# A change to a kernel

A Trainium2 kernel in raw Bass. Each change is traced through the code before it is run; then its result is given, and at the end why.

## The inputs

From the reference program:

~~~python
D_MODEL = 1024
BATCH = 1
SEQ = 256
DEPTH = 2
HEAD_DIM = 64
MLA_HEADS = 6
MLA_NOPE = 64
MLA_ROPE = 32
MLA_V = 64
MLA_Q_RANK = 256
MLA_KV_RANK = 128
ROPE_THETA = 10000.0
MLA_Q_BLOCK = 128
MOBA_HEADS = 6
MOBA_BLOCK = 256
MOBA_TOPK = 3
MOBA_Q_CHUNK = 32
DIL_PATTERNS = ((128, 1), (512, 4), (2048, 16))
DIL_GROUP_HEADS = 4
DIL_HEADS = DIL_GROUP_HEADS * len(DIL_PATTERNS)
N_ALIBI = DIL_HEADS + MOBA_HEADS
N_BRANCHES = 3
D_FF = 2816
NORM_EPS = 1e-6
NEG_INF = -1e30
MLA_IN = MLA_Q_RANK + MLA_KV_RANK + MLA_ROPE
MOBA_IN = 3 * MOBA_HEADS * HEAD_DIM
DIL_IN = 3 * DIL_HEADS * HEAD_DIM
GATE_IN = N_BRANCHES * D_MODEL
IN_COLS = MLA_IN + MOBA_IN + DIL_IN + GATE_IN
MLA_OUT = MLA_HEADS * MLA_V
MOBA_OUT = MOBA_HEADS * HEAD_DIM
DIL_OUT = DIL_GROUP_HEADS * HEAD_DIM
D_MIX = D_MODEL
FOX_HEADS = D_MIX // (4 * HEAD_DIM)
FOX_WIDTH = FOX_HEADS * HEAD_DIM
CONV_CH = D_MIX // 4
CONV_TAPS = 31
NSA_HEADS = D_MIX // (2 * HEAD_DIM)
NSA_WIDTH = NSA_HEADS * HEAD_DIM
def setup_inputs(seed=0):
    out = dict(first_inputs(seed))
    for name, value in second_inputs(seed + 1).items():
        if name != "x":
            out[name + "_2"] = value
    return out
def setup_inputs(seed=0):
    import zlib
    import numpy as np
    out = dict(_drawn_inputs(seed))
    spreads = {}
    factors = {'ffn1_norm': 7.964,
     'mix_norm': 8.0,
     'q_norm': 8.0,
     'kv_norm': 8.0,
     'ffn2_norm': 8.0,
     'final_norm': 5.236,
     'norm_g_2': 5.225,
     'conv_b_2': 5.202,
     'conv_ln_g_2': 8.0,
     'conv_ln_b_2': 8.0,
     'cmp_pe_k_2': 8.0,
     'cmp_pe_v_2': 3.525,
     'final_g_2': 2.736}
    for name, (base, spread) in spreads.items():
        noise = np.random.default_rng([zlib.crc32(name.encode()), seed]).standard_normal(out[name].shape)
        drawn = base * np.exp(spread * noise) if base else spread * noise
        out[name] = jnp.asarray(drawn.astype(out[name].dtype))
    for name, factor in factors.items():
        out[name] = (out[name] * factor).astype(out[name].dtype)
    return out
~~~

## The kernel

This version passes the check below. Parts that the changes do not touch are left out, as marked.

~~~python
from contextlib import ExitStack
import itertools
import math
import numpy as np
import concourse.bass as bass
from concourse import mybir
F = mybir.dt.float32
FR = mybir.dt.float32r
ALU = mybir.AluOpType
ACT = mybir.ActivationFunctionType
AX = mybir.AxisListType.X
DEPTH = 2
FF_T = 22
# ... lines 14 to 20 stand in the diff
NEG = -1e31
QM, KM, VM = 416, 800, 1184
QD, KD, VD = 1568, 2336, 3104
GT = 3872
FQ, FK, FV, FFG, FG = 0, 256, 512, 768, 772
GA, GB, CG = 1028, 1284, 1540
NQ, NKC, NVC, NKS, NVS, NKW, NVW, NGL, NG = 1796, 2308, 2436, 2564, 2692, 2820, 2948, 3076, 3100
# ... lines 28 to 31 left out
def weight_plan():
# ... lines 33 to 43 left out
    for l in range(DEPTH):
# ... lines 45 to 63 left out
    for l in range(DEPTH):
# ... lines 65 to 76 left out
            cols("col2", "w_in_2", l, 8, c)
        rows("fg", "w_in_2", l, range(8), [(FG, 256)], 4)
        for c in [CG, CG + 128]:
            cols("col2", "w_in_2", l, 8, c)
        rows("ng", "w_in_2", l, range(8), [(NG, 512)], 2)
        rows("out", "w_out_2", l, OUT2[0:2], [(0, 1024)], 1)
        rows("pw", "conv_pw_2", l, range(2), [(0, 256)], 2)
# ... lines 84 to 93 stand in the diff
class Engine:
    def __init__(self, sem):
        self.sem, self.count, self.todo, self.seen = sem, 0, [], {}
    def wait(self, *tokens):
        for tok in tokens:
            if tok is None:
                continue
# ... lines 101 to 118 left out
class Ring:
    given = itertools.count(1)
    def __init__(self, items, at=None, free=None, age=None):
        self.items = list(items)
        self.at = list(range(len(self.items))) if at is None else at
        self.free = [None] * len(self.items) if free is None else free
        self.age = [0] * len(self.items) if age is None else age
    def take(self):
        i = min((n for n in self.at if self.free[n] != "taken"), key=lambda n: self.age[n])
        tok, self.free[i] = self.free[i], "taken"
        return i, self.items[i], tok
    def give(self, i, tok):
        self.free[i], self.age[i] = tok, next(Ring.given)
def weave(side, steps, main, main_steps):
    owed, n = 0.0, main_steps / steps
    for weight in side:
        owed += n * (1 if weight is None else weight)
        while owed >= 1:
            owed -= 1
            next(main, None)
    for _ in main:
        pass
def between(gen, other, every):
    for n, w in enumerate(gen):
# ... lines 143 to 146 left out
def pause(n):
    for _ in range(n):
        yield
def until(ready):
    while not ready():
        yield
def drain(gen):
    for _ in gen:
        pass
def build(nc, W, gains, qkg, cst, tab1, tab2, x_in, out, widths, tags):
    ctx = ExitStack()
    with ctx:
        made = {}
        def sb(name, shape, dt=F, c=ctx):
            made[name] = made.get(name, -1) + 1
            return c.enter_context(nc.sbuf_tensor(f"{name}_{made[name]}", shape, dt))
        sem = lambda name: ctx.enter_context(nc.semaphore(name))
        x = sb("x", [128, 2, 1024])
        hh = sb("hh", [128, 8, 256], FR)
        hl = sb("hl", [128, 8, 256], FR)
# ... lines 167 to 173 stand in the diff
        half = sb("half", [128, 4])
        stat = sb("stat", [128, 256])
        mean1 = sb("mean1", [128, 128])
        rsb = sb("rsb", [128, 256])
        idr = sb("idr", [128, 128], FR)
        hide = sb("hide", [128, 128], FR)
        banks = [ctx.enter_context(nc.psum_tensor(f"bank{i}", [128, 512], F)) for i in range(8)]
        ident = kc[:, K_ID:K_ID + 128]
        causal = kc[:, K_CAUSAL:K_CAUSAL + 256]
        xn = wk[:, 0:2048].rearrange("p (t n) -> p t n", t=2)
        pe, act, dve, pool, sp = (Engine(sem(n)) for n in ("s_pe", "s_act", "s_dve", "s_pool", "s_sp"))
        s_raw = [sem(f"s_raw{i}") for i in range(NRAW)]
        s_misc = [sem(f"s_misc{i}") for i in range(6)]
        dma_count = {}
        def load(dst, src, s, *tokens):
            sp.wait(*tokens)
            sp.todo.append(lambda e: e.dma_start(dst, src).then_inc(s, 16))
            dma_count[id(s)] = dma_count.get(id(s), 0) + 16
            return s, dma_count[id(s)]
        bank_free, bank_age = [None] * 8, [0] * 8
        MM, SB, TB, OB, WB, M2, O2, EB, S1, TT, XB = (
            Ring(banks, at, bank_free, bank_age)
            for at in ([0, 1, 2], [3, 4], [5, 6], [7], [0, 1, 2, 3, 4, 7], [0, 1], [7, 2], [0, 1, 4, 2, 7],
                       [3], [5], [6]))
        class Stream:
            def __init__(self):
                self.at = self.split = self.asked = 0
                self.landed, self.parts, self.done_tok, self.raw_free = {}, {}, {}, {}
                self.owed, self.also = [], {}
            def fetch(self, first=NRAW):
                while self.asked < min(len(widths), first) or (
                        self.asked < len(widths) and self.asked - NRAW in self.raw_free):
                    c = self.asked
                    self.asked += 1
                    for f in self.also.pop(c, []):
                        f()
                    i = c % NRAW
                    self.landed[c] = load(raw[i][:, 0:widths[c]], W[c, :, 0:widths[c]], s_raw[i],
                                          self.raw_free.get(c - NRAW))
            def prepare(self, low=None):
                c = self.split
                self.split += 1
                if tags[c] in WHOLE:
                    self.parts[c] = self.landed[c]
                    return
                r, i, w = raw[c % NRAW], c % NSPLIT, widths[c]
                free = self.done_tok.get(c - NSPLIT)
                high = act.op(lambda e: e.activation(whi[i][:, 0:w], r[:, 0:w], ACT.Copy),
                              self.landed[c], free)
                if tags[c] in POOL_LOW and c % 3 == 0:
                    low = pool
                def later():
                    tok = (low or dve).op(lambda e: e.tensor_tensor(wlo[i][:, 0:w], r[:, 0:w],
                                                                    whi[i][:, 0:w].bitcast(F), ALU.subtract),
                                          self.landed[c], high, free)
                    self.parts[c] = [high, tok]
                    self.raw_free[c] = [high, tok]
                    self.fetch()
                self.owed.append(later)
            def lows(self):
# ... lines 234 to 240 stand in the diff
            def next(self, tag):
                c = self.at
# ... lines 243 to 249 stand in the diff
                    self.lows()
                if tag in WHOLE:
                    return c, raw[c % NRAW], None, self.parts[c]
                i = c % NSPLIT
                return c, whi[i], wlo[i], self.parts[c]
            def done(self, c, tok):
                self.done_tok[c] = tok
# ... lines 257 to 259 left out
        st = Stream()
# ... lines 261 to 267 left out
        def tr(dst, src, *tokens, mark=False):
            n = src.shape[0]
            idn = kc[0:n, K_ID:K_ID + n]
            return pe.op(lambda e: e.transpose(dst, src, idn), *tokens, mark=mark)
        def a_copy(dst, src, *tokens):
            return act.op(lambda e: e.activation(dst, src, ACT.Copy), *tokens)
        def a_scaled(dst, src, rs, *tokens):
            return act.op(lambda e: e.activation(dst, src, ACT.Copy, scale=rs), *tokens)
        def v_scaled(dst, src, rs, *tokens):
            return dve.op(lambda e: e.tensor_scalar(dst, src, rs, None, ALU.mult), *tokens)
        def v_copy(dst, src, *tokens):
            return dve.op(lambda e: e.tensor_copy(dst, src), *tokens)
        def a_fn(dst, src, f, *tokens, **kw):
            return act.op(lambda e: e.activation(dst, src, f, **kw), *tokens)
        def tt(eng, dst, a, b, o, *tokens):
            return eng.op(lambda e: e.tensor_tensor(dst, a, b, o), *tokens)
        def ts(eng, dst, a, s1, s2, o1, o2, *tokens):
            if s2 is None:
                return eng.op(lambda e: e.tensor_scalar(dst, a, s1, None, o1), *tokens)
            return eng.op(lambda e: e.tensor_scalar(dst, a, s1, s2, o1, o2), *tokens)
        def stt(dst, a, s, b, o1, o2, *tokens):
            return dve.op(lambda e: e.scalar_tensor_tensor(out=dst, in0=a, scalar=s, in1=b, op0=o1, op1=o2),
                          *tokens)
        def parts_of(hi, lo, src, *tokens):
            h = a_copy(hi, src, *tokens)
            return h, tt(dve, lo, src, hi.bitcast(F), ALU.subtract, h, *tokens)
# ... lines 294 to 297 left out
        def row_group(tag, nk, per, w, a, a_ready, take, hold=1, norm=None, ring=None, fine=False):
# ... lines 299 to 301 left out
            while k < nk:
                held = []
# ... lines 304 to 306 left out
                for t in range(2):
                    for n_, (k0, n, (c, ch, cl, ready)) in enumerate(held):
                        if t == 0 and norm and n_ == hold - 1:
                            norm.second(1)
# ... lines 311 to 317 left out
                        if t == 1:
                            st.done(c, tok)
                            if len(held) > 1:
                                st.ahead(1)
                    if k >= nk:
                        ring.give(got[t][0], take(t, got[t][1], tok))
                    if t == 0:
                        st.lows()
# ... lines 326 to 329 left out
        def col_tile(tag, dst, nk, a, a_ready, *tokens):
            c, ch, cl, ready = st.next(tag)
            for k in range(nk):
# ... lines 333 to 335 left out
                if k == nk // 2 - 1:
                    st.lows()
                    yield None
            st.done(c, tok)
            yield tok
        def col_pair(tag, a, a_ready, take, ring=None):
            ring = ring or MM
            i, bank, free = ring.take()
            for n in range(2):
                for tok in col_tile(tag, bank[:, n * 256:(n + 1) * 256], 8, a, a_ready, free):
                    if tok is None or n == 0:
                        yield
            ring.give(i, take(bank, tok))
            yield
        x_tok = [[None, None], [None, None]]
        def out_rows(tag, nk, a, a_ready, scale, after, order=None, ring=None):
# ... lines 352 to 358 stand in the diff
                for n in range(2):
                    _, bank, free = got[2 * t + n]
                    tok = mm3(bank[:, :], lhs(k, t),
                              (ch[:, n * 512:(n + 1) * 512], cl[:, n * 512:(n + 1) * 512]),
                              at == 0, at == nk - 1, ready, a_ready[k][t] if isinstance(a_ready[k], dict) else a_ready[k], free,
                              mark=(n == 1))
                return tok
            def add(t, tok):
                by, by_tok = scale(t)
                for n in range(2):
                    i, bank, _ = got[2 * t + n]
                    xs = x[:, t, n * 512:(n + 1) * 512]
                    x_tok[t][n] = stt(xs, bank[:, :], by, xs, ALU.mult, ALU.add, tok, by_tok, x_tok[t][n])
                    ring.give(i, x_tok[t][n])
                    after.first(t, n)
            for k in range(nk - held):
                ck = st.next(tag)
                block(0, k, ck)
                st.lows()
                st.done(ck[0], block(1, k, ck))
                yield
            cks = [st.next(tag) for _ in range(held)]
            for n, ck in enumerate(cks):
                tok = block(0, nk - held + n, ck)
                if n == 2:
                    yield
            add(0, tok)
            for n, ck in enumerate(cks):
                tok = block(1, nk - held + n, ck)
                st.done(ck[0], tok)
                if n == 1:
                    after.second(0)
# ... lines 391 to 404 stand in the diff
                hs = slice(h * 512, (h + 1) * 512)
                a = a_fn(scratch[:, t, hs], src[:, t, hs], ACT.Square, *tokens, accum_out=ss[h])
            v = tt(pool, ss[0], ss[0], ss[1], ALU.add, a)
            return a, ss[0], v
        def inverse_root(dst, v, *tokens):
            a = ts(pool, v, v, 1.0 / 1024, EPS, ALU.mult, ALU.add, *tokens)
            return tt(pool, dst, v, half[:, 0:1], ALU.pow, a)
        class Norm:
            count = 0
            xn_free = [None, None]
# ... lines 415 to 421 stand in the diff
                return stat[:, self.col(t) + 2:self.col(t) + 3]
# ... lines 423 to 459 stand in the diff
                    r = inverse_root(self.rs(t), ss, v)
                    r = tt(pool, self.rs(t), self.rs(t), s1[1], ALU.mult, r, r1)
# ... lines 462 to 467 stand in the diff
                    x_tok[t] = [d, d]
            def spread(self):
                i, bank, free = TB.take()
                for t in range(2):
                    tok = tr(bank[:, t * 128:(t + 1) * 128], self.rs(t).broadcast_to([128, 128]), self.rs_tok[t], free,
                             rsb_free[0], mark=(t == 1))
                d = v_copy(rsb[:, :], bank[:, 0:256], tok, rsb_free[0])
                TB.give(i, d)
                return d
        rsb_free = [None]
        class Last:
            def __init__(self):
# ... lines 480 to 486 stand in the diff
                     accum_out=stat[:, col + h:col + h + 1])
                if h == 0:
                    return
                a = act.sem, act.count
                v, rs = stat[:, col:col + 1], stat[:, col + 2:col + 3]
                b = tt(dve, v, v, stat[:, col + 1:col + 2], ALU.add, a)
                b = ts(dve, v, v, 1.0 / 1024, EPS, ALU.mult, ALU.add, b)
# ... lines 494 to 500 stand in the diff
        def h_last():
            return pe.sem, pe.count
        def ffn(norm, after):
            with ExitStack() as c:
                gh = sb("gh", [128, FF_T, 256], FR, c)
                gl = sb("gl", [128, FF_T, 256], FR, c)
                low_tok = [[] for _ in range(FF_T)]
                rows = wk[:, 2048:3072].rearrange("p (t n) -> p t n", t=2)
                silu, both, turned_tok = [None, None], [None, None], [region[0], region[0]]
                def turn_rows(k0, m):
                    for t in range(2):
                        i, bank, free = TB.take()
                        for k in range(m):
                            tok = tr(bank[:, k * 128:(k + 1) * 128], rows[:, t, k * 128:(k + 1) * 128], both[t], free,
                                     mark=(k == m - 1))
                        turned_tok[t] = tok
                        tsl = slice(t * 128, (t + 1) * 128)
                        _, low = parts_of(gh[:, k0:k0 + m, tsl], gl[:, k0:k0 + m, tsl],
                                          bank[:, 0:m * 128].rearrange("p (k n) -> p k n", k=m), tok, region[0])
                        TB.give(i, low)
                        for k in range(k0, k0 + m):
                            low_tok[k].append(low)
                later = None
                for n, (c0, w) in enumerate(FF_GROUPS):
                    def take_gate(t, bank, tok, w=w):
                        silu[t] = a_fn(rows[:, t, 0:w], bank[:, 0:w], ACT.Silu, tok, turned_tok[t], norm.rs_tok[t],
                                       scale=norm.rs(t))
# ... lines 528 to 531 left out
                    gate = row_group("gate", 8, CH // w, w, (hh, hl), norm.ready, take_gate, 1 if n else 4,
# ... lines 533 to 537 left out
                    drain(row_group("up", 8, CH // w, w, (hh, hl), norm.ready, take_up, ring=WB))
                    later = (c0 // 128, w // 128)
                down = out_rows("down", FF_T, (gh, gl), low_tok, lambda t: (norm.rs_half(t), norm.rs_tok[t]), after)
# ... lines 541 to 546 left out
        class Att:
# ... lines 548 to 555 left out
            def scores(self, u):
# ... lines 557 to 559 left out
                at = 0
# ... lines 561 to 578 left out
                u["exp"] = a_fn(buf[:, 0:at], buf[:, 0:at], ACT.Exp, nm, u["den_free"], scale=-1.0, bias=last,
                                accum_out=u["den"])
                u["n"] = at // 128
            def turn(self, u):
                u["pslot"], pt, pfree = self.p.take()
                u["pt"] = pt
                u["got"] = []
                for g in range(0, u["n"], 4):
                    m = min(4, u["n"] - g)
                    i, bank, free = TB.take()
                    for k in range(m):
                        tok = tr(bank[:, k * 128:(k + 1) * 128], u["buf"][:, (g + k) * 128:(g + k + 1) * 128],
                                 u["exp"], free, mark=(k == m - 1))
                    self.n += 1
                    f = v_copy if self.n % 2 else a_copy
                    d = f(pt[:, g * 128:(g + m) * 128], bank[:, 0:m * 128], tok, pfree)
                    TB.give(i, d)
                    u["got"].append(d)
                self.s.give(u["slot"], tok)
# ... lines 598 to 629 left out
        def mixer1(norm, l, after):
            with ExitStack() as c:
# ... lines 632 to 643 left out
                a1 = sb("a1", [128, 2, 416], F, c2)
# ... lines 645 to 657 left out
                for t in range(2):
                    for n, (c0, w) in enumerate(((0, 256), (256, 128))):
                        q = (t * 2 + n) * 3
                        ss, v, rs = (sts[:, q + i:q + i + 1] for i in range(3))
# ... lines 662 to 683 left out
                for t in range(2):
# ... lines 685 to 688 left out
                    _, low = parts_of(ch_[:, :, t * 128:(t + 1) * 128], cl_[:, :, t * 128:(t + 1) * 128],
# ... lines 690 to 756 left out
                        def take(bank, tok, n=n):
                            qk_tok[n] = tt(dve, qk[:, 2 * n:2 * n + 2, :],
                                           bank[:, :].rearrange("p (a b) -> p a b", a=2), rsb2, ALU.mult,
                                           tok, base, rsb_tok)
                            rsb_free[0] = qk_tok[n]
                            return qk_tok[n]
# ... lines 763 to 775 left out
                def group(size, kt0, den_tok, den):
# ... lines 777 to 780 left out
                    def finish(bank, tok, later, t=None):
# ... lines 782 to 787 left out
                        def turn():
                            i, tb, free = TB.take()
                            for k in range(nt):
                                tk = tr(tb[:, k * 128:(k + 1) * 128], aT[:, slot, k * 128:(k + 1) * 128], d, free,
                                        mark=(k == nt - 1))
                            aT_free[slot] = tk
                            tsl = slice(g["t"] * 128, (g["t"] + 1) * 128)
                            _, low = parts_of(bh[:, kt0:kt0 + nt, tsl], bl[:, kt0:kt0 + nt, tsl],
                                              tb[:, 0:w].rearrange("p (k n) -> p k n", k=nt), tk, freed)
                            TB.give(i, low)
                            br_ready[kt0 // 3].append(low)
# ... lines 799 to 802 left out
                col = [16]
# ... lines 804 to 856 left out
                        def take(t, bank, tok, n=n):
                            gate_tok[t, n] = (a_scaled if t else v_scaled)(
                                gates[:, t, n // 2, (n % 2) * 512:(n % 2) * 512 + 512], bank[:, :], norm.rs(t), tok,
                                freed, norm.rs_tok[t])
                            return gate_tok[t, n]
# ... lines 862 to 868 left out
                def sigmoids(hf):
                    hs = slice(hf * 512, hf * 512 + 512)
# ... lines 871 to 873 left out
                def gated(hf, b, t, bank, tok):
                    hs = slice(hf * 512, hf * 512 + 512)
# ... lines 876 to 884 left out
                def turn_merged(hf, toks_):
                    lows = []
                    for t in range(2):
# ... lines 888 to 893 left out
                        _, low = parts_of(hh[:, hf * 4:hf * 4 + 4, tsl], hl[:, hf * 4:hf * 4 + 4, tsl],
# ... lines 895 to 957 left out
        def mixer2_tiles():
            base = region[0]
            new = lambda name, shape, dt=F: sb(name, shape, dt)
            T = {
# ... lines 962 to 986 left out
        def mixer2(norm, l, after, T):
# ... lines 988 to 996 left out
            def pair_parts(high, low, src, *tokens):
                hi = []
# ... lines 999 to 1001 left out
                for g in range(2):
                    p = slice(64 * g, 64 * g + 64)
                    lo = tt(dve, low[p, :, g, :], src[p], high[p, :, g, :].bitcast(F), ALU.subtract, hi[g], *tokens)
# ... lines 1005 to 1099 left out
            def decay():
# ... lines 1101 to 1122 left out
                s1 = ts(pool, ch32, ch32, mk(0), 1.0, ALU.mult, ALU.mult, list(cp))
# ... lines 1124 to 1156 left out
            def tiles():
# ... lines 1158 to 1170 left out
                for kv in range(2):
                    for q in range(4):
                        c_, wr, _, ready = st.next("cmp")
# ... lines 1174 to 1203 left out
            def conv_out():
# ... lines 1205 to 1211 left out
                _, ylow = parts_of(ysh[:, :, :], ysl[:, :, :], cv[:, :, 1, :], d, base)
# ... lines 1213 to 1227 left out
                _, low = parts_of(ysh[:, :, :], ysl[:, :, :], tmp, d)
# ... lines 1229 to 1287 left out
            def scores(u):
# ... lines 1289 to 1294 left out
                mm(dst[:, :, n - 128:n], idr[:, :], hide2, False, False, idr_tok)
                for z, (a, b) in enumerate(rest):
# ... lines 1297 to 1301 left out
                for q in range(2):
                    d = u["den"][q]
                    u["exp"] = a_fn(buf[:, q * n:(q + 1) * n], bank[:, q * n:(q + 1) * n], ACT.Exp, least, tok, sfree,
                                    base, scale=-1.0, bias=nm[:, q:q + 1], accum_out=sm[:, d:d + 1])
                u["group"]["last"]["exp"] = u["exp"]
                ring.give(i, u["exp"])
            turned_n, late = [0], [False]
            def turn(u):
                m = 2 * (u["t"] + 1)
                u["pi"], pt, pfree = pring.take()
                u["pt"] = pt
                i, bank, free = TT.take()
                for k in range(m):
                    tok = tr(bank[:, k * 128:(k + 1) * 128], u["buf"][:, k * 128:(k + 1) * 128], u["exp"], free,
                             mark=(k == m - 1))
                turned_n[0] += 1
                f = v_copy if turned_n[0] % 3 == 0 else a_copy
                u["got"] = f(pt[:, 0:m * 128], bank[:, 0:m * 128], tok, pfree)
                TT.give(i, u["got"])
                sring.give(u["i"], tok)
            def values(u):
# ... lines 1323 to 1326 left out
                for q in range(2):
                    for k in range(n):
                        tok = mm(bank[:, u["col"][q]:u["col"][q] + 64],
                                 u["pt"][:, (q * n + k) * 128:(q * n + k + 1) * 128], u["v"][q][k], k == 0, k == n - 1,
                                 u["got"], free, u["v_ready"], mark=(q == 1 and k == n - 1))
                pring.give(u["pi"], tok)
                toks["v_read"] = tok
                g["left"] -= 1
                if not g["left"]:
                    O2.give(i, g["finish"](bank, tok))
            kct = []
            def compressed():
# ... lines 1339 to 1354 stand in the diff
                        tok = tr(bank[:, (2 * kv + k) * 30:(2 * kv + k + 1) * 30],
                                 hidr[:, kv, k * 128:(k + 1) * 128], toks["gelu"], free, mark=(kv == 1 and k == 1))
                hid_tok = v_scaled(hid[:, :, :], bank[:, 0:120].rearrange("p (a b) -> p a b", a=2), 0.5, tok, base)
                XB.give(i, hid_tok)
                yield from pause(3)
                i, bank, free = XB.take()
                for kv in range(2):
                    w2 = par[:, (PW_W2K, PW_W2V)[kv]:(PW_W2K, PW_W2V)[kv] + 128].rearrange("p (k d) -> p k d", k=2)
                    for g in range(2):
                        for k in range(2):
                            tok = mm(bank[0:15, kv * 128 + g * 64:kv * 128 + (g + 1) * 64],
                                     hid[:, kv, k * 30 + g * 15:k * 30 + (g + 1) * 15], w2[:, k, :],
                                     k == 0, k == 1, hid_tok, free, tab2_tok, mark=(kv == 1 and g == 1 and k == 1))
                d = v_copy(kcv[:, :, :], bank[0:15, 0:256].rearrange("p (a b) -> p a b", a=2), tok, base)
                XB.give(i, d)
                yield from pause(2)
                kc3 = kcv[:, 0, :].rearrange("p (g d) -> p g d", g=2)
                cc = kc[0:15, K_COSC:K_COSC + 8].unsqueeze(1).broadcast_to([15, 2, 8])
                sc = kc[0:15, K_SINC:K_SINC + 8].unsqueeze(1).broadcast_to([15, 2, 8])
# ... lines 1374 to 1377 left out
                r1 = tt(pool, v1, mt[0], mt[1], ALU.subtract, r)
                r2 = tt(pool, v2, mt[2], mt[3], ALU.add, r, r1)
                yield from pause(3)
                i, bank, free = XB.take()
                tok = tr(bank[:, 0:15], kcv[:, 0, :], r2, free, mark=True)
                kct.extend(pair_parts(kch[:, :, 0:15].unsqueeze(1), kcl[:, :, 0:15].unsqueeze(1),
                                      bank[:, 0:15].unsqueeze(1), tok, zero, base))
                XB.give(i, kct[1])
                yield from pause(3)
                i, bank, free = XB.take()
                tok = mm(bank[0:120, 0:128], rep, kcv[:, 1, :], True, True, d, free, mark=True)
                for g in range(2):
                    vb = tt(dve, vbd[:, 4 * g:4 * g + 4, :],
                            bank[0:120, g * 64:(g + 1) * 64].unsqueeze(1).broadcast_to([120, 4, 64]),
                            bd[:, 4 * g:4 * g + 4, :], ALU.mult, tok, base)
                XB.give(i, vb)
                yield from pause(3)
# ... lines 1395 to 1440 left out
            def layer_norm():
# ... lines 1442 to 1457 left out
                va, rs = sm[:, 388:390], sm[:, 390:392]
# ... lines 1459 to 1473 left out
            def nsa_out(t):
# ... lines 1475 to 1484 left out
                _, low = parts_of(qTh[:, :, tsl], qTl[:, :, tsl], bank[:, :].rearrange("p (k n) -> p k n", k=4), tok,
# ... lines 1486 to 1489 left out
            def fox_out():
                lows = []
# ... lines 1492 to 1502 left out
                _, low = parts_of(fqh[:, :, :], fql[:, :, :], bank[:, :].rearrange("p (k n) -> p k n", k=2), tok, read)
# ... lines 1504 to 1531 left out
            def tick():
                owed[0] += 22 / 54
                while owed[0] >= 1 and main_left[0]:
# ... lines 1535 to 1546 left out
            for i in range(n + 3):
# ... lines 1548 to 1552 left out
                if 0 <= i - 2 < n:
                    turn(at_pair[i - 2])
# ... lines 1555 to 1559 left out
            Norm.xn_free = [toks["v_read"]] * 2
            next(finale)
            drain(main)
            while blocks:
# ... lines 1564 to 1567 left out
                    next(ending)
            for z in sides:
                drain(z)
            mixed[4:8] = [nsa_low] * 4
            next(ending)
            drain(finale)
            yield from ending
# ... lines 1575 to 1602 stand in the diff
            if l == 0:
                for n in range(6):
                    ts_ = slice(n * T1_COLS // 6, (n + 1) * T1_COLS // 6)
                    def piece(ts_=ts_):
                        tab_at[0] = load(tab[:, ts_], tab1[:, ts_], s_misc[5])
                    st.also[20 + 7 * n] = [piece]
            run_phase(ffn(cur, nxt))
            tab_tok = tab_at[0]
# ... lines 1611 to 1620 stand in the diff
                for n in range(3):
                    ts_ = slice(n * T2_COLS // 3, (n + 1) * T2_COLS // 3)
# ... lines 1623 to 1639 stand in the diff
        block = ctx.enter_context(nc.Block())
        @block.sync
        def _(e):
            sp.run(e)
        @block.gpsimd
        def _(e):
            pool.run(e)
        @block.scalar
        def _(e):
            act.run(e)
        @block.vector
        def _(e):
            dve.run(e)
        @block.tensor
        def _(e):
# ... lines 1655 to 1657 left out
def constants():
    f = np.float32
    kc = np.zeros((128, K_END), f)
    kc[:, K_ID:K_ID + 128] = np.eye(128)
    q = np.arange(128)[:, None]
    k = np.arange(256)[None, :]
    dist = 128 + q - k
    kc[:, K_CAUSAL:K_CAUSAL + 256] = np.where(dist >= 0, 0, NEG)
    pos = np.arange(256, dtype=f)
    def rot(theta, n, pos):
        inv = f(theta) ** (-np.arange(0, n, 2, dtype=f) / f(n))
        ang = pos[:, None] * inv[None, :]
        return np.cos(ang), np.sin(ang)
    def by_tile(a):
        return a.reshape(2, 128, -1).transpose(1, 0, 2).reshape(128, -1)
    for (c, s), tab in (((K_COS, K_SIN), rot(10000.0, 32, pos)), ((K_COS2, K_SIN2), rot(500000.0, 16, pos))):
        for at, a in zip((c, s), tab):
            a = by_tile(a)
            kc[:, at:at + a.shape[1]] = a
    end = np.arange(15) * 16 + 31
    tq = np.arange(256)[:, None]
    kc[:, K_CM:K_CM + 30] = by_tile(np.where(end[None, :] <= tq, 0, -1e30).astype(f))
    kc[:, K_RV:K_RV + 2] = by_tile((tq >= 31).astype(f))
    cos, sin = rot(500000.0, 16, end.astype(f))
    kc[0:15, K_COSC:K_COSC + 8] = cos
    kc[0:15, K_SINC:K_SINC + 8] = sin
    for h in range(4):
        j = h // 2
        for n, sign in ((0, -1), (1, 1)):
            kc[8 * n + h, K_FM + 0] = sign
            kc[8 * n + 4 + h, K_FM + 1] = sign
        kc[[h, 4 + h], K_FM + 2 + 2 * j] = 1
        kc[[8 + h, 12 + h], K_FM + 3 + 2 * j] = 1
        kc[[8 + h, 12 + h], K_FM + 6 + 2 * h] = 1
        kc[[h, 4 + h], K_FM + 7 + 2 * h] = 1
    slopes = f(2.0) ** (f(-8.0) * np.arange(1, 19, dtype=f) / f(18))
    t1 = np.zeros((128, 18, 256), f)
    for h in range(4):
        for g, (ok, _) in enumerate(((dist <= 128, 1), (dist % 4 == 0, 4), (dist % 16 == 0, 16))):
            t1[:, h * 3 + g] = np.where((dist >= 0) & ok, -8 * slopes[g * 4 + h] * dist, NEG)
    for h in range(6):
        t1[:, 12 + h] = np.where(dist >= 0, -8 * slopes[12 + h] * dist, NEG)
    t2 = np.zeros((128, T2_PAR), f)
# ... lines 1701 to 1706 left out
    return kc, t1.reshape(128, -1), t2
def params(inp, l):
    p = np.zeros((128, PW_COLS), np.float32)
    p[:, PW_TAPS:PW_TAPS + 62] = inp["conv_w_2"][l].reshape(31, 2, 128).transpose(2, 1, 0).reshape(128, 62)
    for at, name in ((PW_B, "conv_b_2"), (PW_G, "conv_ln_g_2"), (PW_LB, "conv_ln_b_2")):
        p[:, at:at + 2] = inp[name][l].reshape(2, 128).T
    for at, name in ((PW_PEK, "cmp_pe_k_2"), (PW_PEV, "cmp_pe_v_2")):
        p[:, at:at + 16] = inp[name][l].reshape(16, 128).T
    for at, name in ((PW_W2K, "cmp_k_w2_2"), (PW_W2V, "cmp_v_w2_2")):
        p[:, at:at + 128] = inp[name][l].reshape(2, 128, 64).transpose(1, 0, 2).reshape(128, 128)
    p[:, PW_FB:PW_FB + 4] = inp["fox_b_2"][l][None, :]
    return p
def kernel(**inputs):
    import concourse.bacc as bacc
    from concourse.bass_utils import run_bass_kernel_spmd
    inp = {k: np.asarray(v) for k, v in inputs.items()}
    plan = weight_plan()
    widths = [sum(p[4] for p in pieces) for _, pieces in plan]
    W = np.zeros((len(plan), 128, CH), np.float32)
    for c, (_, pieces) in enumerate(plan):
        at = 0
# ... lines 1728 to 1737 stand in the diff
        "x_in": inp["x"][0],
    }
    arrays = {k: np.ascontiguousarray(v) for k, v in arrays.items()}
    nc = bacc.Bacc("TRN2", target_bir_lowering=False, num_devices=1)
    aps = {k: nc.dram_tensor(k, v.shape, F, kind="ExternalInput").ap() for k, v in arrays.items()}
    out = nc.dram_tensor("out", (256, 1024), F, kind="ExternalOutput").ap()
    build(nc, **aps, out=out, widths=widths, tags=[t for t, _ in plan])
    r = run_bass_kernel_spmd(nc, [arrays], core_ids=[0])
    return r.results[0]["out"].reshape(1, 256, 1024)
~~~

## The check

Each version is built for the chip and then run in the instruction-level simulator with its race detector on. The run must end, and the outputs must be finite and agree with the reference within bounds. A version can fail by a data race, a semaphore race, a deadlock, NaN or inf, wrong values, a read of memory that it has not written, or a refusal by the build. The simulator fills memory that was never written with NaN and refuses most reads of bytes that still belong to an earlier tile.

## Change 1, to the kernel above

~~~diff
--- before.py
+++ after.py
@@ -14,7 +14,8 @@
 FF_GROUPS = [(0, 512), (512, 512), (1024, 512), (1536, 512), (2048, 512), (2560, 256)]
 CH = 1024
 NRAW = 4
-NSPLIT = 4
+NSPLIT = 5
+HELD = 4
 WHOLE = ("cmp",)
 EPS = 1e-6
 BIG = 3e38
@@ -84,10 +85,10 @@
         rows("out", "w_out_2", l, OUT2[2:], [(0, 1024)], 1)
     return plan
 GAINS = ([(n, l) for l in range(DEPTH) for n in ("ffn1_norm", "mix_norm", "ffn2_norm")]
-         + [("final_norm", None), ("norm_g_2", 0), ("norm_g_2", 1), ("final_g_2", None)])
-K_ID, K_CAUSAL, K_COS, K_SIN, K_COS2, K_SIN2, K_CM, K_RV, K_COSC, K_SINC, K_FM, K_END = (
-    0, 128, 384, 416, 448, 464, 480, 510, 512, 520, 528, 544)
-T1_COLS, T2_COLS = 18 * 256, 1872
+         + [("final_norm", None), ("norm_g_2", 0), ("norm_g_2", 1)])
+K_ID, K_CAUSAL, K_COS, K_SIN, K_COS2, K_SIN2, K_CM, K_RV, K_COSC, K_SINC, K_FM, K_GAIN, K_END = (
+    0, 128, 384, 416, 448, 464, 480, 510, 512, 520, 528, 544, 616)
+T1_COLS, T2_COLS, T2_GAIN = 18 * 256, 1872, 2560
 T2_TRI, T2_BD, T2_R, T2_PAR = 0, 512, 1024, 1152
 PW_TAPS, PW_B, PW_G, PW_LB, PW_PEK, PW_PEV, PW_W2K, PW_W2V, PW_FB, PW_COLS = (
     0, 62, 64, 66, 68, 84, 100, 228, 356, 360)
@@ -167,7 +168,6 @@
         raw = [sb(f"raw{i}", [128, CH]) for i in range(NRAW)]
         whi = [sb(f"whi{i}", [128, CH], FR) for i in range(NSPLIT)]
         wlo = [sb(f"wlo{i}", [128, CH], FR) for i in range(NSPLIT)]
-        gbc = [sb(f"gbc{i}", [128, 1024]) for i in range(2)]
         kc = sb("kc", [128, K_END])
         tab = sb("tab", [128, T1_COLS])
         wk = sb("wk", [128, 3072])
@@ -234,7 +234,7 @@
                 while self.owed:
                     self.owed.pop(0)()
             def ahead(self, n, low=None):
-                while n and self.split < len(widths) and self.split - NSPLIT in self.done_tok:
+                while n and self.split in self.landed and self.split - NSPLIT in self.done_tok:
                     self.prepare(low)
                     self.lows()
                     n -= 1
@@ -243,7 +243,7 @@
                 assert tags[c] == tag, (tags[c], tag, c)
                 self.at += 1
                 self.lows()
-                while self.split < min(len(widths), c + NSPLIT) and (
+                while self.split < c + NSPLIT and self.split in self.landed and (
                         self.split < NSPLIT or self.split - NSPLIT in self.done_tok):
                     self.prepare()
                 if c not in self.parts:
@@ -352,7 +352,7 @@
             ring = ring or WB
             got = [ring.take() for _ in range(4)]
             lhs = a if callable(a) else lambda k, t: [p[:, k, t * 128:(t + 1) * 128] for p in a]
-            held = NSPLIT
+            held = HELD
             def block(t, at, ck):
                 c, ch, cl, ready = ck
                 k = order[at] if order else at
@@ -391,14 +391,6 @@
                 if n < held - 1:
                     st.ahead(1)
             add(1, tok)
-        gain_at = [0]
-        gain_free = [None, None]
-        gain_tok = {}
-        def load_gain():
-            n = gain_at[0]
-            if n < len(GAINS):
-                gain_tok[n] = load(gbc[n % 2][:, :], gains[n], s_misc[n % 2], gain_free[n % 2])
-            gain_at[0] += 1
         def mean_square(col, t, src, scratch, *tokens):
             ss = [stat[:, col + i:col + i + 1] for i in range(2)]
             for h in range(2):
@@ -415,7 +407,7 @@
             def __init__(self, gains=1):
                 self.n, self.gains = Norm.count, gains
                 Norm.count += gains
-                self.row, self.ready, self.rs_tok, self.first_ms = [[None, None], [None, None]], {}, [None, None], {}
+                self.row, self.ready, self.rs_tok = [[None, None], [None, None]], {}, [None, None]
             def col(self, t):
                 return (2 * self.n + t) * 6
             def rs(self, t):
@@ -423,37 +415,40 @@
             def rs_half(self, t):
                 return stat[:, self.col(t) + 3:self.col(t) + 4]
             def first(self, t, h):
-                n, hs = self.n, slice(h * 512, (h + 1) * 512)
-                xs = x[:, t, hs]
+                self.row[t][h] = x_tok[t][h]
+            def turn(self, t, n):
+                i, bank, free = TB.take()
+                for k in range(4):
+                    src = x[:, t, (n * 4 + k) * 128:(n * 4 + k + 1) * 128]
+                    tok = tr(bank[:, k * 128:(k + 1) * 128], src, self.row[t][n], free, mark=(k == 3))
                 if self.gains == 2:
-                    ss = stat[:, self.col(t) + 4 + h:self.col(t) + 5 + h]
-                    a = a_fn(xn[:, t, hs], xs, ACT.Square, x_tok[t][h], Norm.xn_free[t], accum_out=ss)
-                    self.first_ms[t, h] = a
-                    x_tok[t][h] = tt(dve, xs, xs, gbc[n % 2][:, hs], ALU.mult, a, gain_tok[n])
-                    if t == 1 and h == 1:
-                        gain_free[n % 2] = x_tok[t][h]
-                    n += 1
-                self.row[t][h] = tt(dve, xn[:, t, hs], xs, gbc[n % 2][:, hs], ALU.mult, x_tok[t][h], gain_tok[n],
-                                    Norm.xn_free[t])
-                if t == 1 and h == 1:
-                    gain_free[n % 2] = self.row[t][h]
-            def second(self, t):
-                for n in range(2):
-                    i, bank, free = TB.take()
-                    for k in range(4):
-                        src = xn[:, t, (n * 4 + k) * 128:(n * 4 + k + 1) * 128]
-                        tok = tr(bank[:, k * 128:(k + 1) * 128], src, self.row[t][n], free, mark=(k == 3))
-                    hi = hh[:, n * 4:n * 4 + 4, t * 128:(t + 1) * 128]
-                    lo = hl[:, n * 4:n * 4 + 4, t * 128:(t + 1) * 128]
-                    _, low = parts_of(hi, lo, bank[:, :].rearrange("p (k n) -> p k n", k=4), tok)
-                    TB.give(i, low)
-                    self.ready[t, n] = low
-                Norm.xn_free[t], ss, v = mean_square(self.col(t), t, x, xn, x_tok[t], tok)
+                    g, g_tok = both_gains, both_tok
+                else:
+                    g, g_tok = kc[:, K_GAIN + self.n * 8:K_GAIN + (self.n + 1) * 8], kc_tok
+                each = [(bank[:, k * 128:(k + 1) * 128], g[:, n * 4 + k:n * 4 + k + 1],
+                         *(z[:, n * 4 + k, t * 128:(t + 1) * 128] for z in (hh, hl))) for k in range(4)]
+                for src, gk, hi, lo in each:
+                    high = a_scaled(hi, src, gk, tok, g_tok)
+                for src, gk, hi, lo in each:
+                    low = stt(lo, src, gk, hi.bitcast(F), ALU.mult, ALU.subtract, high, g_tok)
+                TB.give(i, low)
+                self.ready[t, n] = low
+                self.turned = tok
+            def squares(self, t):
+                if self.gains == 2:
+                    s1 = [stat[:, self.col(t) + 4 + h:self.col(t) + 5 + h] for h in range(2)]
+                    for h in range(2):
+                        hs = slice(h * 512, (h + 1) * 512)
+                        a1 = a_fn(xn[:, t, hs], x[:, t, hs], ACT.Square, x_tok[t][h], Norm.xn_free[t], accum_out=s1[h])
+                    for h in range(2):
+                        hs = slice(h * 512, (h + 1) * 512)
+                        x_tok[t][h] = tt(dve, x[:, t, hs], x[:, t, hs], tab[:, T2_GAIN + h * 512:T2_GAIN + (h + 1) * 512],
+                                         ALU.mult, a1, self.turned, tab_at[0])
+                Norm.xn_free[t], ss, v = mean_square(self.col(t), t, x, xn, x_tok[t], Norm.xn_free[t])
                 if self.gains == 1:
                     r = inverse_root(self.rs(t), ss, v)
                 else:
-                    s1 = [stat[:, self.col(t) + 4 + h:self.col(t) + 5 + h] for h in range(2)]
-                    b = tt(pool, s1[0], s1[0], s1[1], ALU.add, self.first_ms[t, 0], self.first_ms[t, 1])
+                    b = tt(pool, s1[0], s1[0], s1[1], ALU.add, a1)
                     r1 = inverse_root(s1[1], s1[0], b)
                     for _ in range(2):
                         v = tt(pool, ss, ss, s1[1], ALU.mult, v, r1)
@@ -462,6 +457,10 @@
                     self.kept = self.kept + [(t, s1[1], r1)] if t else [(t, s1[1], r1)]
                 b = ts(pool, self.rs_half(t), self.rs(t), 0.5, 1.0, ALU.mult, ALU.mult, r)
                 self.rs_tok[t] = b
+            def second(self, t):
+                for n in range(2):
+                    self.turn(t, n)
+                self.squares(t)
             def keep(self):
                 for t, r1, r1_tok in self.kept:
                     d = v_scaled(x[:, t, :], x[:, t, :], r1, r1_tok, x_tok[t], Norm.xn_free[t])
@@ -480,7 +479,7 @@
                 self.n = Norm.count
                 Norm.count += 1
             def first(self, t, h):
-                n, g = self.n, gbc[self.n % 2]
+                n, g = self.n, tab[:, T2_GAIN + 1024:T2_GAIN + 2048]
                 col = (2 * n + t) * 6
                 hs = slice(h * 512, (h + 1) * 512)
                 a_fn(xn[:, t, hs], x[:, t, hs], ACT.Square, x_tok[t][h], Norm.xn_free[t],
@@ -494,7 +493,7 @@
                 b = tt(pool, rs, v, half[:, 0:1], ALU.pow, b)
                 for q in range(2):
                     qs = slice(q * 512, (q + 1) * 512)
-                    x_tok[t][q] = stt(x[:, t, qs], x[:, t, qs], rs, g[:, qs], ALU.mult, ALU.mult, b, gain_tok[n], a)
+                    x_tok[t][q] = stt(x[:, t, qs], x[:, t, qs], rs, g[:, qs], ALU.mult, ALU.mult, b, tab2_tok, a)
                 Last.done = load(out[t * 128:(t + 1) * 128, :], x[:, t, :], s_misc[3], x_tok[t])
             def second(self, t):
                 return
@@ -1339,16 +1338,17 @@
                 yield from until(lambda: "hid" in toks)
                 i, src, tok = toks["hid"]
                 c = math.sqrt(2 / math.pi)
+                yield
                 e = a_fn(hidr[:, :, :], src, ACT.Square, tok, base)
-                yield
+                yield from pause(2)
                 d = ts(dve, hidr[:, :, :], hidr[:, :, :], 0.044715 * c, c, ALU.mult, ALU.add, e)
                 d = tt(dve, hidr[:, :, :], hidr[:, :, :], src, ALU.mult, d)
-                yield
+                yield from pause(2)
                 e = a_fn(hidr[:, :, :], hidr[:, :, :], ACT.Tanh, d)
                 yield from pause(2)
                 toks["gelu"] = stt(hidr[:, :, :], hidr[:, :, :], 1.0, src, ALU.add, ALU.mult, e)
                 M2.give(i, toks["gelu"])
-                yield from pause(2)
+                yield from pause(3)
                 i, bank, free = XB.take()
                 for kv in range(2):
                     for k in range(2):
@@ -1575,28 +1575,26 @@
             region[0] = h_last()
         half_tok = pool.op(lambda e: e.memset(half[:, :], -0.5))
         mean_tok = pool.op(lambda e: e.memset(mean1[:, :], 1.0 / 256))
+        kc_tok = load(kc[:, :], cst, s_misc[3])
         x_tok = [[load(x[:, 0, :], x_in[0:128, :], s_misc[4])] * 2, None]
-        load_gain()
-        kc_tok = load(kc[:, :], cst, s_misc[3])
         st.fetch(2)
         x_tok[1] = [load(x[:, 1, :], x_in[128:256, :], s_misc[2])] * 2
         st.fetch()
-        load_gain()
         pool.wait(half_tok, mean_tok)
         pe.wait(kc_tok, mean_tok)
-        idr_tok = [a_copy(idr[:, :], ident, kc_tok),
-                   ts(dve, hide[:, :], causal[:, 128:256], -1.0, None, ALU.mult, None, kc_tok)]
+        both_gains = stat[:, 240:248]
+        both_tok = tt(pool, both_gains, *(kc[:, K_GAIN + n * 8:K_GAIN + (n + 1) * 8] for n in (6, 7)), ALU.mult, kc_tok)
         cur = Norm()
         for t in range(2):
             for h in range(2):
                 cur.first(t, h)
-            if t == 0:
-                cur.second(0)
-                st.prepare()
-                st.lows()
-                st.prepare()
-                st.lows()
-        load_gain()
+        for n in range(2):
+            cur.turn(0, n)
+            st.prepare()
+            st.lows()
+        cur.squares(0)
+        idr_tok = [a_copy(idr[:, :], ident, kc_tok),
+                   ts(dve, hide[:, :], causal[:, 128:256], -1.0, None, ALU.mult, None, kc_tok)]
         tab2_tok, tab_at = None, [None]
         for l in range(DEPTH):
             nxt = Norm()
@@ -1611,10 +1609,8 @@
             if l == 0:
                 dve.wait(kc_tok)
                 act.wait(kc_tok)
-            load_gain()
             cur, nxt = nxt, Norm()
             run_phase(mixer1(cur, l, nxt))
-            load_gain()
             cur, nxt = nxt, Norm(gains=1 + (l == DEPTH - 1))
             if l == DEPTH - 1:
                 done = dve.sem, dve.count
@@ -1623,17 +1619,17 @@
                     def piece(ts_=ts_):
                         tab_at[0] = load(tab[:, ts_], tab2[:, ts_], s_misc[5], done)
                     st.also[st.asked + 16 + 7 * n] = [piece]
+                for n in range(2):
+                    def piece(n=n):
+                        tab_at[0] = load(tab[:, T2_GAIN + n * 1024:T2_GAIN + (n + 1) * 1024], gains[n], s_misc[5], done)
+                    st.also[st.asked + 37 + 7 * n] = [piece]
             run_phase(ffn(cur, nxt))
             tab2_tok = tab_at[0]
-            load_gain()
-            if l == DEPTH - 1:
-                load_gain()
             cur = nxt
         tiles2 = mixer2_tiles()
         for l in range(DEPTH):
             nxt = Last() if l == DEPTH - 1 else Norm()
             run_phase(mixer2(cur, l, nxt, tiles2))
-            load_gain()
             cur = nxt
         sp.wait(Last.done)
         assert st.at == len(widths)
@@ -1728,10 +1724,12 @@
         for name, l, k, col, w in pieces:
             W[c, :, at:at + w] = inp[name][l][k * 128:(k + 1) * 128, col:col + w]
             at += w
-    gains = np.stack([np.broadcast_to(inp[n] if l is None else inp[n][l], (128, 1024)) for n, l in GAINS])
+    gains = np.stack([np.broadcast_to(inp[n], (128, 1024)) for n in ("final_norm", "final_g_2")])
     qkg = np.stack([np.broadcast_to(np.concatenate([inp["q_norm"][l], inp["kv_norm"][l]]), (128, 384))
                     for l in range(DEPTH)])
     kc, t1, t2 = constants()
+    for n, (name, l) in enumerate(GAINS):
+        kc[:, K_GAIN + n * 8:K_GAIN + (n + 1) * 8] = (inp[name] if l is None else inp[name][l]).reshape(8, 128).T
     arrays = {
         "W": W, "gains": gains, "qkg": qkg, "cst": kc, "tab1": t1,
         "tab2": np.concatenate([t2] + [params(inp, l) for l in range(DEPTH)], axis=1),
~~~

### Trace

1. Hunks in order.
   - `NSPLIT` goes from 4 to 5 and `HELD = 4` is new. `whi` and `wlo` gain one slot each.
   - `GAINS` loses `final_g_2`. `K_GAIN` is 544, `K_END` is 616, `T2_GAIN` is 2560.
   - `gbc` is removed.
   - `ahead` and `next` now test `self.split in self.landed`.
   - `out_rows` holds `HELD` chunks.
   - `load_gain` and its tokens go.
   - `Norm` is rewritten: `first` records a token, `turn` transposes `x` and applies gains per partition, and `squares` does the statistics.
   - `Last` reads gains from `tab`.
   - `compressed` gets a few more yields.
   - The start-up is reordered and `both_gains` sits in `stat[:, 240:248]`.
   - Two gain pieces go into `tab` on `s_misc[5]`.
   - The host packs the gains into `kc`.

2. Weight slots. Can `next(c)` return a chunk that was never prepared? At start `fetch` asks chunks 0 to 3. Two `prepare`/`lows` pairs set `raw_free` for 0 and 1, so 4 and 5 are asked and `split` is 2. `next(0)` then prepares 2, 3 and 4, all landed, into slots 2, 3 and 4. `next(1)` runs `lows` first, which asks 6, 7 and 8; chunk 5 needs `done_tok[0]` and waits. In a middle trip, `next(c)` runs `lows` before its loop, so c-4 has freed its raw buffer and c has been asked. The done condition needs c-5. With four chunks held, `next(c+3)` needs c-2, finished before the hold. At the end `split in landed` is false past the last chunk, which replaces the old `len(widths)` bound.

3. Slot reuse. `free = self.done_tok.get(c - NSPLIT)` is the PE token of the last reader of slot c % 5. If c-5 was a `cmp` chunk, the slot's last real user was earlier still, and its matmuls precede the token on PE; the tensor engine page has matmuls completing in program order. For `cmp`, `prepare` reads `self.landed[c]`, now guarded by the landed test. The lines of `done` that free a raw buffer for `cmp` are left out.

4. Could raw loads deadlock with five splits over four raw buffers? Chunk c+4's DMA waits on `raw_free[c]`, whose two operations were emitted before `fetch` was called. Every wait names an operation already emitted, so no cycle forms here.

5. Gain columns. Entries 0 to 5 are the layer gains in use order, 6 is `final_norm`, and 7 and 8 are `norm_g_2`. `Norm.count` gives n = 0 to 5 for the single norms. The double norm has n = 6 and moves the count to 8, the next `Norm` is n = 8 and `Last` is 9. The last slice is `kc[:, 608:616]`, which fits. `reshape(8, 128).T` puts channel k*128+p at [p, k], and after transposing, the partition is the channel, so `g[:, n * 4 + k:n * 4 + k + 1]` is the right scalar. `Last` reaches column 119 of `stat`, so `both_gains` at 240 is clear of every printed column.

6. `turn`. PE waits on `self.row[t][n]`, the token of the last writer of that half of `x`, and on `free`. `kc` is covered by `pe.wait(kc_tok)`. ACT writes four `hi` slices from PSUM after `tok`. DVE computes `src * gk - hi` after `high`, the last of the four on ACT's strict FIFO. `low` is the last DVE read and follows ACT's reads, so ACT and DVE never meet in the bank and `TB.give(i, low)` covers both. `stt` takes one PSUM tensor and one SBUF tensor, within the limit of one PSUM input that the PSUM page of the Trainium skill states. The [128,1] scale on ACT is the form `a_scaled` already has, and `hh` and `hl` are `FR` outputs as `parts_of` wrote them.

7. Are earlier readers of `hh` done before `hi` is written? `tok` follows their matmuls on PE, so yes.

8. PE now reads `x` itself, a new hazard against the next writers.
   - With one gain, the next write is `add`, which waits for a later matmul token from the same PE queue.
   - With two gains, the multiply by `tab` waits on `a1, self.turned`, where `self.turned` is the last transpose of this t and `a1` the later of two squares. `keep` waits on `x_tok[t]` and `Norm.xn_free[t]`, which follow that.

9. `squares` scratch. `xn` is written by the first squares, then by `mean_square`. The second write waits on `x_tok[t]`, a DVE token after `a1`. The earlier owner of `wk` is covered by `Norm.xn_free[t]`, passed to both; mixer2 sets it to `toks["v_read"]`. The old PE reads of `xn` are gone, so dropping that wait loses nothing.

10. Values with two gains. `a1` sums x², x becomes x·g6, and `ss` sums (x·g6)². `r1` comes from the first sum, `ss` is multiplied twice by `r1`, and `rs` ends as r1·r2. `hh` carries x·g6·g7, so the row scale gives x·g6·g7·r1·r2, the wanted product. `keep` then leaves x·g6·r1 as the residual. These agree.

11. Table gains. `tab` has 4608 columns, and 2560 + 2048 = 4608. T2 ends at 1872. Are the gain pieces issued before `squares` takes `tab_at[0]`? The FFN has five groups of 4+4 chunks and one of 2+2, so 44, then 22 for down: 66. Pieces hang at `st.asked` plus 16, 23, 30, 37 and 44, while asked leads at by only a few, so all five are issued before the ending of `out_rows` calls `after.second(0)`. `tab_at[0]` is then the total over every load on `s_misc[5]`, and a wait for a total cannot be met by part of the loads.

12. Do the gain loads overwrite live T1 data? They wait on `done`, the DVE count after the last mixer1. The T1 readers are in left-out lines; DVE's last `add` waits on PE's output product, after the scores. Whether mixer2 touches `tab` above 1872 does not show. `Last` waits on `tab2_tok`, assigned after that FFN.

13. `s_misc[3]`: `kc` is the first load on it and `Last` adds much later, so `kc_tok` still means 16. `s_misc[4]` and `s_misc[2]` keep one x half each. `both_tok` is a Pool product of two SBUF slices after `kc_tok`; `turn` hands it to ACT and DVE. `idr_tok` moves later but keeps its token.

14. `compressed` holds its M2 bank about three yields longer. M2 has banks 0 and 1, and `Ring.take` fails if both are taken. The other takers and the consumers of `kct` are left out, so this stays a residual risk. `XB` is never held over a yield in the printed lines.

15. Space: `gbc` frees 8192 bytes per partition, the fifth split adds 8192, and `kc` adds 288. Growth is small.

16. No fault was found. The riskiest new access is the in-place multiply of `x` while PE transposes it, closed by `ALU.mult, a1, self.turned, tab_at[0]`. What remains is the M2 hold and 288 bytes of growth. The forecast is that the version passes.

Verdict before the run: it passes the check (chance of passing: 82 in 100).

### Result

The version passed the check. It also gave the right result on a Trainium2 chip.

## Why change 1 passed

A near version failed with a data race:

~~~text
PsumBankConflict: PSUM bank conflict (core 0): DVE READ(bank5) and the earlier Activation READ(bank5) both use PSUM bank 5, partitions 0-31, and nothing orders them: the earlier instruction is Activation instruction #4 and engine DVE is only synchronized with Activation instructions through #1.
Prior Instruction I-2008 : ACT Activation out=[dt.float32r@hh_0_set+768:[[2048, 128], [1, 128]]] in=[dt.float32@bank5_set+384:[[512, 128], [1, 128]], 0, dt.float32@kc_0_set+547:[[616, 128], [1, 1]], 0] func=ActivationFunctionType.Copy  update:S[s_act]++1
[cut]
~~~

From that version to this one:

~~~diff
--- before.py
+++ after.py
@@ -422,14 +422,14 @@
                     src = x[:, t, (n * 4 + k) * 128:(n * 4 + k + 1) * 128]
                     tok = tr(bank[:, k * 128:(k + 1) * 128], src, self.row[t][n], free, mark=(k == 3))
-                for k in range(4):
-                    at = n * 4 + k
-                    if self.gains == 2:
-                        g, g_tok = both_gains[:, at:at + 1], both_tok
-                    else:
-                        g, g_tok = kc[:, K_GAIN + self.n * 8 + at:K_GAIN + self.n * 8 + at + 1], kc_tok
-                    hi, lo = (z[:, at, t * 128:(t + 1) * 128] for z in (hh, hl))
-                    src = bank[:, k * 128:(k + 1) * 128]
-                    high = a_scaled(hi, src, g, tok, g_tok)
-                    low = stt(lo, src, g, hi.bitcast(F), ALU.mult, ALU.subtract, high, g_tok)
+                if self.gains == 2:
+                    g, g_tok = both_gains, both_tok
+                else:
+                    g, g_tok = kc[:, K_GAIN + self.n * 8:K_GAIN + (self.n + 1) * 8], kc_tok
+                each = [(bank[:, k * 128:(k + 1) * 128], g[:, n * 4 + k:n * 4 + k + 1],
+                         *(z[:, n * 4 + k, t * 128:(t + 1) * 128] for z in (hh, hl))) for k in range(4)]
+                for src, gk, hi, lo in each:
+                    high = a_scaled(hi, src, gk, tok, g_tok)
+                for src, gk, hi, lo in each:
+                    low = stt(lo, src, gk, hi.bitcast(F), ALU.mult, ALU.subtract, high, g_tok)
                 TB.give(i, low)
                 self.ready[t, n] = low
~~~

The easiest place to break is PSUM in `Norm.turn`: ACT and DVE both read one transposed bank, four slices each. The PSUM page counts reads by two engines of one bank and quadrant as a collision, even at disjoint columns.

The near version alternated `a_scaled` and `stt` inside one `for k in range(4)`. Each `stt` waited only for the `high` of its own slice, so ACT could read the next slice while DVE read the previous one. Its message shows this: the earlier ACT read is at `bank5_set+384` with scale `kc_0_set+547`, the k = 3 slice (3·128, and 544 + 3). It is Activation instruction #4, while DVE is synchronized only through #1. The DVE instruction is not printed; likely it is the k = 0 `stt`.

The passing version issues all four ACT reads first. `high` then names the last one, and `low = stt(lo, src, gk, hi.bitcast(F), ALU.mult, ALU.subtract, high, g_tok)` makes every DVE read wait for it. ACT's strict FIFO puts the other three before it. `TB.give(i, low)` frees the bank after the last DVE read.

The rule comes from the PSUM page and the message together. This version also gave the right result on a chip.

The trace in hindsight. The forecast was right. Step 6 decided it: it noted that `high` is "the last of the four on ACT's strict FIFO" and that ACT and DVE never meet in the bank, which is the ordering the near version lacked.

No step's conclusion is false; only step 5's column 119 is loose, since it is the end of the six-column block at (2·9 + 1)·6 = 114, while `Last` touches nothing above column 116. Recounted: 5·(4+4) + (2+2) + 22 = 66 chunks; 2560 + 2048 = 4608 columns; 72 new `kc` columns are 288 bytes; 544 + 9·8 = 616.

Steps 3, 12 and 14 leaned on left-out lines: the raw release in `done`, the T1 readers and mixer2's use of `tab`, and the other M2 takers. The pass settles those three doubts for the simulator's run, including the longer M2 hold and the space growth of step 15.

To carry over. When one PSUM bank and quadrant is read in slices by both ACT and DVE, with the ACT reads first, check that the token each DVE read waits on covers the last ACT read of that bank and quadrant, not just the ACT read of the same slice.
